# A change to a kernel

A Trainium2 kernel in raw Bass. Each change is traced through the code before it is run; then its result is given, and at the end why.

## The inputs

From the reference program:

~~~python
D_MODEL = 1024
BATCH = 1
SEQ = 128
DEPTH = 2
DEC_BATCH = 1
DEC_SEQ = 256
PAST_LEN = 128
GRID_W = 64
EPS = 1e-6
NEG_BIG = -1e30
ATTN_QBLK = 128
A_HEADS = 4
A_DIM = 32
ROPE_BASE = 10000.0
B_HEADS = 4
B_DK = 64
B_DV = 64
B_CHUNK = 32
C_HEADS = 4
C_DIM = 64
NA_WIN_H = 8
NA_WIN_W = 16
NA_QW = 16
NA_KW = NA_QW + NA_WIN_W
D_GROUPS = 4
D_GROUP_DIM = 64
A_W = A_HEADS * 2 * A_DIM
B_KW = B_HEADS * B_DK
B_VW = B_HEADS * B_DV
C_W = C_HEADS * C_DIM
D_W = D_GROUPS * D_GROUP_DIM
MIX_W = A_W + B_VW + C_W + D_W
PROJ_SPLITS = (A_W, A_W, A_W, B_KW, B_KW, B_KW, B_VW, B_VW, C_W, C_W, C_W, D_W)
PROJ_W = 3 * A_W + 3 * B_KW + 2 * B_VW + 3 * C_W + D_W
N_EXPERTS = 16
N_GROUPS = 4
TOP_K = 2
D_EXPERT = 512
kernel_name = "hybrid_dit_prefix_step"
_drawn_inputs = setup_inputs
def setup_inputs(seed: int = 0) -> dict:
    key = jax.random.key(seed)
    ks = jax.random.split(key, 26)
    f32 = jnp.float32
    nrm = lambda k, shape, s: jax.random.normal(k, shape, f32) * s
    return {
        "x_prompt": nrm(ks[0], (BATCH, SEQ, D_MODEL), 1.0),
        "x_sample": nrm(ks[1], (DEC_BATCH, DEC_SEQ, D_MODEL), 1.0),
        "cache_diff_k": nrm(ks[2], (DEC_BATCH, DEPTH, A_HEADS, PAST_LEN, 2 * A_DIM), 1.0),
        "cache_diff_v": nrm(ks[3], (DEC_BATCH, DEPTH, A_HEADS, PAST_LEN, 2 * A_DIM), 1.0),
        "cache_na_k": nrm(ks[4], (DEC_BATCH, DEPTH, C_HEADS, PAST_LEN, C_DIM), 1.0),
        "cache_na_v": nrm(ks[5], (DEC_BATCH, DEPTH, C_HEADS, PAST_LEN, C_DIM), 1.0),
        "state_hgrn": nrm(ks[6], (DEC_BATCH, DEPTH, 2, B_HEADS, B_DK, B_DV), 0.5),
        "c": nrm(ks[7], (DEC_BATCH, D_MODEL), 1.0),
        "c_ctx": nrm(ks[8], (D_MODEL,), 1.0),
        "norm1_g": 1.0 + nrm(ks[9], (DEPTH, D_MODEL), 0.05),
        "norm2_g": 1.0 + nrm(ks[10], (DEPTH, D_MODEL), 0.05),
        "ada_w": nrm(ks[11], (DEPTH, D_MODEL, 6 * D_MODEL), 0.5 * D_MODEL ** -0.5),
        "ada_b": nrm(ks[12], (DEPTH, 6 * D_MODEL), 0.02),
        "w_in": nrm(ks[13], (DEPTH, D_MODEL, PROJ_W), D_MODEL ** -0.5),
        "w_out": nrm(ks[14], (DEPTH, MIX_W, D_MODEL), MIX_W ** -0.5),
        "diff_lambda": nrm(ks[15], (DEPTH, 4, A_DIM), 0.1),
        "diff_subln_g": 1.0 + nrm(ks[16], (DEPTH, 2 * A_DIM), 0.05),
        "hgrn_lb_logits": nrm(ks[17], (DEPTH, 2, B_KW), 0.5),
        "hgrn_norm_g": 1.0 + nrm(ks[18], (DEPTH, B_DV), 0.05),
        "na_rpb": nrm(ks[19], (DEPTH, C_HEADS, 2 * NA_WIN_H - 1, 2 * NA_WIN_W - 1), 0.5),
        "router_w": nrm(ks[20], (D_MODEL, N_EXPERTS), D_MODEL ** -0.5),
        "router_b": nrm(ks[21], (N_EXPERTS,), 0.01),
        "moe_w_gate": nrm(ks[22], (DEPTH, N_EXPERTS, D_MODEL, D_EXPERT), D_MODEL ** -0.5),
        "moe_w_up": nrm(ks[23], (DEPTH, N_EXPERTS, D_MODEL, D_EXPERT), D_MODEL ** -0.5),
        "moe_w_down": nrm(ks[24], (DEPTH, N_EXPERTS, D_EXPERT, D_MODEL), D_EXPERT ** -0.5),
        "final_norm_g": 1.0 + nrm(ks[25], (D_MODEL,), 0.05),
    }
def setup_inputs(seed=0):
    import zlib
    import numpy as np
    out = dict(_drawn_inputs(seed))
    spreads = {}
    factors = {'state_hgrn': 8.0, 'hgrn_norm_g': 4.049}
    for name, (base, spread) in spreads.items():
        noise = np.random.default_rng([zlib.crc32(name.encode()), seed]).standard_normal(out[name].shape)
        drawn = base * np.exp(spread * noise) if base else spread * noise
        out[name] = __import__('jax').numpy.asarray(drawn.astype(out[name].dtype))
    for name, factor in factors.items():
        out[name] = (out[name] * factor).astype(out[name].dtype)
    return out
~~~

## The kernel

This version passes the check below. Parts that the changes do not touch are left out, as marked.

~~~python
import math
from contextlib import ExitStack
import numpy as np
import concourse.bass as bass
from concourse import mybir
F32 = mybir.dt.float32
U32 = mybir.dt.uint32
ALU = mybir.AluOpType
ACT = mybir.ActivationFunctionType
AX = mybir.AxisListType.X
P = 128
D = 1024
KC = D // P
L = 2
NT = 3
T = NT * P
# ... lines 17 to 20 left out
NE = 16
FE = 512
FC = FE // P
BANKS = 8
# ... lines 25 to 37 left out
EXP_PER_BODY = 4
CAP = 96
SMALL = 64
FIXED = 2
CAPS = [CAP, CAP, SMALL, CAP] + [SMALL, CAP, SMALL, CAP] * 2 + [SMALL] * 4
RANKS = NE - FIXED
NLARGE = CAPS[FIXED:].count(CAP)
RANK_OF = [CAPS[FIXED:at].count(CAPS[at]) + (0 if CAPS[at] == CAP else NLARGE) for at in range(FIXED, NE)]
MAXOV = 9
QT = 32
NOWHERE = 1 << 20
EMPTY = 1024
EJOBS = ["xt0", "xt1", "zt", "a", "dn0", "dn1", "u"]
NBODY = NE // EXP_PER_BODY
LATE = 2
# ... lines 53 to 58 stand in the diff
def use_of(kind, i, es):
    if isinstance(i, int):
        return uses_before(kind, i * EXP_PER_BODY + es)
    per_body = uses_before(kind, 2 * EXP_PER_BODY) - uses_before(kind, EXP_PER_BODY)
    return i * per_body + (uses_before(kind, EXP_PER_BODY + es) - per_body)
def cap_of(i, es):
    return CAPS[i * EXP_PER_BODY + es] if isinstance(i, int) else CAPS[EXP_PER_BODY + es]
# ... lines 66 to 109 left out
    kind = what[0]
    if kind in ("cq", "ck", "cvdu"):
# ... lines 112 to 151 left out
        for job in layer_jobs(l):
# ... lines 153 to 160 left out
        for b, kind in enumerate(EJOBS):
# ... lines 162 to 166 left out
        for n_cm, kind in enumerate(("xt0", "xt1", "a", "u", "zt", "dn0")):
# ... lines 168 to 171 left out
def hybrid_step(nc, x_prompt, x_sample, cache_diff_k, cache_diff_v, cache_na_k, cache_na_v, state_hgrn, ada_w, ada_b,
# ... lines 173 to 176 left out
    with ExitStack() as ctx:
        def sb(name, shape, dt=F32):
            return ctx.enter_context(nc.sbuf_tensor(name, shape, dt))
        def sem(name):
            return ctx.enter_context(nc.semaphore(name))
# ... lines 182 to 184 left out
        gate = sb("gate", [P, 2, D])
        big = sb("big", [P, 7168])
        dbuf = sb("dbuf", [P, 2 * DCOLS])
        bbuf = sb("bbuf", [P, 3852])
# ... lines 189 to 200 left out
        lst = sb("lst", [P, NE, 4], U32)
        lsto = sb("lsto", [P, 4], U32)
# ... lines 203 to 208 left out
        ps = ctx.enter_context(nc.psum_tensor("ps", [P, BANKS, 512], F32))
        def carve(buf, at, *shape):
            names = "abcde"[:len(shape)]
            v = buf[:, at:at + int(np.prod(shape))]
            if len(shape) == 1:
                return v
            return v.rearrange(f"p ({' '.join(names)}) -> p {' '.join(names)}", **dict(zip(names, shape)))
# ... lines 216 to 225 left out
        cqT = carve(big, NT * PTOK, HP, T)
        ckT = carve(big, NT * PTOK + HP * T, HP, 4 * P)
        xn = carve(big, 0, NT, D)
        htok = carve(big, 0, NT, D)
        xov = carve(big, 0, D)
        ybuf = carve(big, NT * D, 2, D)
        sS = carve(big, NT * D + 2 * D, FE)
        zb = carve(big, NT * D + 2 * D + FE, FE)
        sU = carve(big, NT * D + 2 * D + 2 * FE, FE)
# ... lines 235 to 237 left out
            return v.rearrange("p (q c) -> p q c", c=FC)
        def hidden_half(t, b):
            return htok[:, t, :].rearrange("p (k q a) -> p q k a", k=KC, q=KC)[:, 4 * b:4 * b + 4]
        def by_row(v):
            return v.rearrange("p (q a k) -> p q k a", q=4, k=KC)
# ... lines 243 to 248 stand in the diff
        C2 = carve(bbuf, 3 * HP * T, HP, NT, 258)
        inplace = carve(bbuf, 20 * P, 2 * NT, CAP)
        record = carve(bbuf, 20 * P + 2 * NT * CAP, 2 * NT, 3, NE)
        moved_lists = carve(bbuf, 0, RANKS, 3, RANKS)
        lists = carve(bbuf, 3 * RANKS * RANKS, 3 * NE)
        picked = carve(bbuf, 3 * RANKS * RANKS + 3 * NE, RANKS, 3)
# ... lines 255 to 277 left out
        rows = rtmp[:, :]
# ... lines 279 to 329 left out
        def rtr(*shape):
            v = carve(attT[:, :, :].rearrange("p a b -> p (a b)"), rtr_at[0], *shape)
            rtr_at[0] += int(np.prod(shape))
            return v
# ... lines 334 to 337 left out
        logit, score, selv = rtr(NT, NE), rtr(NT, NE), rtr(NT, NE)
        eqv, oh1, oh2, rest, slotc = (rtr(NT * 4, 4) for _ in range(5))
        both, tmp3 = strided(oh1, 0, [NT * NE, 2], [NE, NT], [1, NE]), rtr(2, NT, NE)
        slotf = rtr(NT, 2)
        place6, kept = rtr(2 * NT), rtr(2 * NT)
        tokf = rtr(NT)
        posn, selm = rtr(NT, NE), rtr(NT, NE)
        cnt, novv, pin, pexc, ex2 = (rtr(NE) for _ in range(5))
        above_at = rtr_at[0]
        above = rtr(RANKS, RANKS)
        perm_at = rtr_at[0]
        perm = rtr(RANKS, RANKS)
        mat, mat2 = (carve(attT[:, :, :].rearrange("p a b -> p (a b)"), at, MAXOV, NE) for at in (above_at, perm_at))
        key, erank, over, order, is_late = rtr(RANKS), rtr(NE), rtr(NE), rtr(RANKS), rtr(NE)
        oeid, orow = rtr(MAXOV), rtr(MAXOV)
        m1, m2, gsc, gsel = (rtr(NT * 4) for _ in range(4))
# ... lines 354 to 359 stand in the diff
        d_x, d_const, d_par, d_row, d_out = (sem(n) for n in ("x_landed", "consts_landed", "params_landed", "rows_landed", "outputs_stored"))
        d_st, d_y = sem("scan_states_stored"), sem("y_stored")
        d_tabs, d_nk = sem("masks_and_records_landed"), sem("new_keys_stored")
# ... lines 363 to 378 stand in the diff
        skew = nc.dram_tensor("skew_rows", (L * H * RPB_H, GRID_W, RPER), F32, kind="Internal").ap()
        d_cache, d_state, d_bias, d_fin = (sem(n) for n in ("cache_landed", "state_landed", "bias_landed", "final_gain_landed"))
        ch_dve, ch_act, ch_pool = (sem(n) for n in ("vector_step", "scalar_step", "pool_step"))
        s_expc, s_sc, s_lbl, s_lbe = (sem(n) for n in ("exp_c_ready", "silu_c_ready", "init_exponents_ready", "init_exps_ready"))
        s_ss, s_xn = (sem(n) for n in ("sumsq_ready", "xnorm_ready"))
        s_mod, s_e, s_f, s_lf = (sem(n) for n in ("modulation_ready", "exp_z_ready", "forget_ready", "log_forget_ready"))
        s_diff, s_dec, s_X = (sem(n) for n in ("exponents_ready", "decays_ready", "operands_ready"))
        s_rope, s_bias, s_mx, s_pr, s_w = (sem(n) for n in ("rope_done", "bias_masked", "neg_max_ready", "c_latent_probs_ready", "weights_ready"))
        s_pss, s_psd, s_post = (sem(n) for n in ("sub_meansq_ready", "sub_deviations_ready", "subnorm_ready"))
        s_rows, s_half, s_up = sem("modulation_blocks_read"), sem("up_halves_copied"), sem("up_halves_added")
        s_yh = sem("result_halves_copied")
        s_diag, s_sq, s_rstd = sem("gate_diagonals_ready"), sem("head_squares_ready"), sem("head_rstd_ready")
        s_x, s_rl, s_re, s_y = (sem(n) for n in ("residual_done", "logits_ready", "router_exp_ready", "result_ready"))
        def bank(job, i=0):
            b, nth = place[job]
            return b, nth + i
        def begin(pe, job, i=0):
# ... lines 396 to 401 left out
        def ready(eng, job, i=0):
            b, nth = bank(job, i)
            eng.wait_ge(full[b], nth)
            return ps[:, b, :]
        def moved(eng, job, i=0):
            b, nth = bank(job, i)
            eng.wait_ge(free[b], nth)
        def release(eng, ins, job, i=0):
            b, nth = bank(job, i)
            ins.then_inc(free[b], 1)
            eng.wait_ge(free[b], nth)
# ... lines 413 to 418 left out
        def block_read(sp, blk):
            if blk[0] == "ada":
                sp.wait_ge(s_rows, MOD_ORDER.index(blk[1:]) + 1)
# ... lines 422 to 443 left out
        def product_of(l, i, es):
            kind = "u" if cap_of(i, es) == CAP else "a"
            return (kind, l), use_of(kind, i, es)
        def queue_place(kind, e):
            return next(q for q in range(3 * NE) if queued(q) == (kind, e))
        def exponents(eng, step, l, u):
            t, hp = UNITS[u]
            c2, out = C2[:, hp, t, :], dec[u % 2]
            for n, m in enumerate(LEVELS):
# ... lines 453 to 455 left out
                step(eng.tensor_tensor(strided(out, n * 2 * P + P + m, [-P, 2], [M, nb], [1, m]), right, ref, ALU.subtract))
                step(eng.tensor_tensor(strided(out, n * 2 * P, [P, 2], [M, nb], [1, m]), ref, left, ALU.subtract))
            at = NLEV * 2 * P
            step(eng.tensor_copy(out[:, at:at + P], c2[:, 1:129]))
            step(eng.tensor_copy(out[:, at + 3 * P:at + 4 * P], c2[:, 129:257]))
            step(eng.tensor_scalar(out[:, at + P:at + 2 * P], c2[:, 129:257], -1.0, c2[:, 257:258], ALU.mult, ALU.add))
# ... lines 462 to 469 stand in the diff
        def stored(eng, l, i, c):
            n = 16 * ((NE - LATE) // 2 * l + c // 2)
            if isinstance(i, int):
                if n + 16 * (EXP_PER_BODY // 2) * i > 0:
                    eng.wait_ge(d_sc[c % 2], n + 16 * (EXP_PER_BODY // 2) * i)
            else:
                eng.wait_ge(d_sc[c % 2], i * (16 * (EXP_PER_BODY // 2)) + n)
        block = ctx.enter_context(nc.Block())
        @block.sync
        def _(sp):
            sp.dma_start(par[:, :], params).then_inc(d_par, 16)
            def overflow_weights(l):
                o_ = ov[l]
                sp.wait_ge(s_nov, l + 1)
                n_ov = sp.value_load(ovt[0:1, 0:1], min_val=0, max_val=MAXOV)
                with sp.If(n_ov > 0):
                    for q in range(3, ESLOTS):
                        blk = ("expert", l, q)
                        sp.wait_ge(landed[SLOT_OF[blk]], 16 * NTH[blk])
                    sp.wait_ge(o_["table_ready"], 1)
                    with sp.Fori(0, n_ov) as r:
# ... lines 491 to 495 left out
                        sp.wait_ge(o_["tensor"], 4 * r + 4)
                        sp.sem_inc(sync_passed, 1)
# ... lines 498 to 500 left out
            def expert_block(l, j, landed_):
                kind_, e_ = queued(j)
                view, kc = {"a": (moe_w_gate, KC), "u": (moe_w_up, KC), "dn1": (moe_w_down, FC)}[kind_]
                if e_ >= FIXED:
                    if (l, e_) not in held:
                        if e_ == FIXED:
                            sp.wait_ge(s_order, l + 1)
# ... lines 508 to 511 left out
            for l in range(L):
                for i_n, blk in enumerate(ISSUE[l]):
# ... lines 514 to 522 left out
                    elif kind == "expert":
                        if j == HELD[l]:
                            sp.wait_ge(d_g[0], 16 * (NE // 2 * l + 1))
                        if j < ESLOTS and n >= SLOTS - 1:
                            if n == SLOTS + 1:
                                ready(sp, ("wo", l, 1, NT - 1))
                            else:
                                ready(sp, ("ao", l, len(ATT) - 1))
                                ready(sp, ("bo", l, NT - 1))
# ... lines 532 to 534 left out
                    else:
                        src = (w_in if kind == "win" else w_out)[l, :, j * 512:(j + 1) * 512]
                        sp.dma_start(slot_of(n).rearrange("p (k n) -> p k n", k=KC),
                                     src.rearrange("(k p) n -> p k n", p=P)).then_inc(landed[n], 16)
                moved(sp, ("lst", l))
                sp.wait_ge(s_late, l + 1)
                for s in range(2):
                    for b in range(2):
                        moved(sp, ("gbc", l, 1, s, b))
                for b in range(2):
# ... lines 545 to 551 stand in the diff
            sp.wait_ge(d_y, 16 * NT)
            sp.wait_ge(d_out, 16 * 3 * L)
            sp.wait_ge(d_nk, 16 * L)
        @block.gpsimd
        def _(pool):
            n_pool = [0]
            def step(ins):
                n_pool[0] += 1
                ins.then_inc(ch_pool, 1)
                pool.wait_ge(ch_pool, n_pool[0])
# ... lines 562 to 572 left out
            for l in range(L):
# ... lines 574 to 603 left out
                if l == 0:
                    for rows_, src in ((yrow[0:2 * P], x_prompt[0]), (yrow[2 * P:2 * T], x_sample[0])):
                        pool.dma_start(rows_.rearrange("(p k) d -> p k d", k=2),
                                       src.unsqueeze(1).broadcast_to([src.shape[0], 2, D])).then_inc(d_init, 16)
# ... lines 608 to 661 left out
                def gather(e):
                    cap = CAPS[e]
# ... lines 664 to 671 left out
                with pool.If(n_ov > 0):
                    pool.dma_start(table.rearrange("(p r) w -> p (r w)", p=P), slots0[:, 0:4 * NE * NT]).then_inc(o_["table_cleared"], 16)
                    pool.wait_ge(o_["table_cleared"], 16)
                    pool.wait_ge(o_["slots_ready"], 1)
                    for t in range(NT):
                        for k in range(2):
                            pool.indirect_dma_start(table, bass.IndirectOffsetOnAxis(slotu[:, t, k:k + 1], 0), pay[:, t, k, :],
                                                    None).then_inc(o_["slots_scattered"], 16)
                    pool.wait_ge(o_["slots_scattered"], 16 * 2 * NT)
                    pool.wait_ge(o_["table_ready"], 1)
                    with pool.Fori(0, n_ov) as r:
                        row = pool.value_load(ovt[0:1, bass.ds(r + (1 + MAXOV), 1)], min_val=0, max_val=(NE - 1) * T + 3 * CAP)
                        pool.dma_start(lsto[0:CAP, :], table[bass.ds(row, CAP)]).then_inc(o_["list_landed"], 16)
                        pool.wait_ge(o_["list_landed"], 16 * r + 16)
                        pool.sem_inc(pool_passed, 1)
                        pool.indirect_dma_start(xov[0:CAP, :], None, hrow, bass.IndirectOffsetOnAxis(lsto[0:CAP, 0:1], 0)).then_inc(o_["gathered"], 16)
                        pool.wait_ge(o_["vector"], 4 * r + 4)
                        pool.sem_inc(pool_passed, 1)
                        pool.indirect_dma_start(yrow, bass.IndirectOffsetOnAxis(lsto[0:CAP, 1:2], 0), ybuf[0:CAP, 0, :], None,
                                                bounds_check=2 * T - 1, oob_is_err=False).then_inc(o_["stored"], 16)
                        pool.wait_ge(o_["stored"], 16 * r + 16)
                        pool.sem_inc(pool_passed, 1)
                for e in range(NE + 1):
                    if e + 2 < NE:
                        ready(pool, ("xt1", l), e)
                        if e + 2 == FIXED:
                            pool.wait_ge(s_perm, l + 1)
                        gather(e + 2)
                    if l == 0 and e == 1:
# ... lines 701 to 716 stand in the diff
        @block.scalar
        def _(act):
            n_act = [0]
            def step(ins):
                n_act[0] += 1
                ins.then_inc(ch_act, 1)
                act.wait_ge(ch_act, n_act[0])
            def apart(ins):
                n_act[0] += 1
                ins.then_inc(ch_act, 1)
            def settled():
                act.wait_ge(ch_act, n_act[0])
            def squares_of(n, t):
                if n:
                    act.wait_ge(s_x, NT * (n - 1) + t + 1)
                elif t == 0:
# ... lines 733 to 735 left out
                act.activation(rs[:, t:t + 1], ss[:, t:t + 1], ACT.Sqrt, scale=1.0 / D, bias=eps).then_inc(s_ss, 1)
# ... lines 737 to 747 left out
            def rows_out(q, rows=rows):
                if q:
                    ready(act, ("mod", q - 1))
                act.wait_ge(s_rows, 4 * (q + 1))
                act.activation(rows, ps[:, MOD_BANK, :], ACT.Copy).then_inc(free[MOD_BANK], 1)
# ... lines 753 to 787 left out
            act.activation(e1, par_c, ACT.Exp, scale=-1.0).then_inc(s_expc, 1)
            for l in range(L):
# ... lines 790 to 800 left out
                act.activation(E, Z, ACT.Exp, scale=-1.0).then_inc(s_e, 1)
# ... lines 802 to 839 left out
                def attend(i):
                    if i < len(ATT):
# ... lines 842 to 849 left out
                        else:
                            scale = 32 ** -0.5 if m == "A" else 64 ** -0.5
# ... lines 852 to 915 left out
                act.activation(score, logit, ACT.Exp, scale=-1.0).then_inc(s_re, 1)
# ... lines 917 to 922 left out
                def expert(i, es, first=False, last=False, next_=True):
                    e = i * EXP_PER_BODY + es
                    if not last:
                        p = ready(act, ("a", l), e)
                        if not first:
                            moved(act, *product_of(l, i, es - 1))
                        if cap_of(i, es) == CAP:
                            act.activation(by_chunk(sS)[0:CAP], in_rows(p)[0:CAP], ACT.Silu)
                            release(act, act.activation(by_chunk(sU)[2 * QT:CAP], in_rows(p)[CAP:P], ACT.Copy), ("a", l), e)
                        else:
                            act.activation(by_chunk(sS)[0:SMALL], in_rows(p)[SMALL:P], ACT.Silu).then_inc(s_silu, 1)
                    if not first and (last or next_):
                        p, cap = ready(act, ("zt", l), e - 1), cap_of(i, es - 1)
                        release(act, act.activation(last_products if last else products_turned(cap), turned_rows(p, cap), ACT.Copy), ("zt", l), e - 1)
                    if next_:
                        turned_out(e + 1, (es + 1) % 2, cap_of(i, es + 1))
# ... lines 939 to 961 stand in the diff
                with act.If(n_ov > 0):
                    with act.Fori(0, n_ov) as r:
                        act.wait_ge(o_["tensor"], 4 * r + 2)
                        act.activation(sS[0:CAP], ps[0:CAP, 2, :], ACT.Silu).then_inc(o_["scalar"], 1)
                        act.wait_ge(o_["stored"], 16 * r + 16)
                if AHEAD[l]:
                    rows_out(group(*AHEAD[l][-1]), rows2)
                turned_out(0, 0, CAPS[0])
                for e in range(EXP_PER_BODY):
                    expert(0, e, first=(e == 0))
                with act.Fori(1, NBODY - 1) as i:
                    for e in range(EXP_PER_BODY):
                        expert(i, e)
                for e in range(EXP_PER_BODY):
                    expert(NBODY - 1, e, next_=(e < EXP_PER_BODY - 1))
                expert(NBODY, 0, last=True, next_=False)
            sum_squares(2 * L)
        @block.vector
        def _(dve):
            n_dve = [0]
            def step(ins):
                n_dve[0] += 1
                ins.then_inc(ch_dve, 1)
                dve.wait_ge(ch_dve, n_dve[0])
            def apart(ins):
                n_dve[0] += 1
                ins.then_inc(ch_dve, 1)
            def settled():
                dve.wait_ge(ch_dve, n_dve[0])
# ... lines 991 to 1123 left out
            for l in range(L):
# ... lines 1125 to 1172 left out
                def attend(i):
                    if i < len(ATT):
# ... lines 1175 to 1187 left out
                        else:
                            nm = 2 if m == "A" else 1
                            scale = 32 ** -0.5 if m == "A" else 64 ** -0.5
# ... lines 1191 to 1194 left out
                            dve.tensor_scalar(nmx[:, i % 2, 0:nm], mx[:, i % 2, 0:nm], -scale, None, ALU.mult).then_inc(s_mx, 1)
# ... lines 1196 to 1330 left out
                dve.tensor_scalar(lst[0:CAP, 0:FIXED, 0], p[0:CAP, 0:FIXED], float(EMPTY), None, ALU.add).then_inc(s_lst, 1)
                release(dve, dve.tensor_copy(lists[0:CAP], p[0:CAP, 0:3 * NE]), ("lst", l))
# ... lines 1333 to 1339 left out
                step(dve.tensor_scalar(lst[0:CAP, 0:FIXED, 1], lists[0:CAP, NE:NE + FIXED], float(EMPTY), None, ALU.add))
                dve.tensor_copy(lst[0:CAP, 0:FIXED, 2].bitcast(F32), lists[0:CAP, 2 * NE:2 * NE + FIXED]).then_inc(s_lst, 1)
                def in_order():
# ... lines 1343 to 1348 left out
                                           strided(perm[0:CAP], 0, [RANKS, RANKS], [0, 3], [1, RANKS]), ALU.mult))
                    step(dve.tensor_reduce(picked[0:CAP], moved_lists[0:CAP], AX, ALU.add))
                    step(dve.tensor_scalar(lst[0:CAP, FIXED:NE, 0:2], picked[0:CAP, :, 0:2], float(EMPTY), None, ALU.add))
                    dve.tensor_copy(lst[0:CAP, FIXED:NE, 2].bitcast(F32), picked[0:CAP, :, 2]).then_inc(s_perm, 1)
                    dve.wait_ge(s_perm, l + 1)
# ... lines 1354 to 1359 stand in the diff
                        turned_out(e + 1, (es + 1) % 2, cap_of(i, es + 1))
                    else:
                        p, cap = ready(dve, ("zt", l), e - 1), cap_of(i, es - 1)
                        release(dve, dve.tensor_copy(products_turned(cap), turned_rows(p, cap)), ("zt", l), e - 1)
                    if cap_of(i, es) == SMALL:
                        p = ready(dve, ("a", l), e)
                        dve.wait_ge(s_silu, use_of("small", i, es) + uses_before("small", NE) * l + 1)
                        ready(dve, ("zt", l), e - 1)
                        out, silu = (v.rearrange("p (c q) -> p c q", c=FC)[0:SMALL] for v in (zb, sS))
                        release(dve, dve.scalar_tensor_tensor(out=out, in0=silu, scalar=gate_of(e)[0:SMALL], in1=p.rearrange("p (q c) -> p c q", c=FC)[0:SMALL],
                                                              op0=ALU.mult, op1=ALU.mult), ("a", l), e)
                    else:
                        n_u = use_of("u", i, es)
                        p = ready(dve, ("u", l), n_u)
                        dve.wait_ge(s_half, n_u + uses_before("u", NE) * l + 1)
                        dve.tensor_tensor(sU.rearrange("p (c q) -> p c q", c=FC)[0:2 * QT], sU.rearrange("p (c q) -> p c q", c=FC)[0:2 * QT],
                                          p.rearrange("p (q c) -> p c q", c=FC)[0:2 * QT], ALU.add).then_inc(s_up, 1)
                        dve.wait_ge(s_up, n_u + uses_before("u", NE) * l + 1)
# ... lines 1378 to 1391 stand in the diff
                with dve.If(n_ov > 0):
                    n_own = [0]
                    def own(ins):
                        n_own[0] += 1
                        ins.then_inc(o_["vector_step"], 1)
                        dve.wait_ge(o_["vector_step"], n_own[0])
# ... lines 1398 to 1402 left out
                    dve.tensor_copy(slotu[:, :, :], slotf).then_inc(o_["slots_ready"], 1)
                    own(dve.tensor_tensor(pexc, pin, novv, ALU.subtract))
# ... lines 1405 to 1420 left out
                    dve.tensor_copy(ovt[0:1, 1 + MAXOV:1 + 2 * MAXOV], orow[0:1, :]).then_inc(o_["table_ready"], 1)
                    dve.wait_ge(o_["slots_ready"], 1)
                    dve.wait_ge(o_["table_ready"], 1)
                    with dve.Fori(0, n_ov) as r:
                        def sub(ins, n):
                            ins.then_inc(o_["vector"], 1)
                            dve.wait_ge(o_["vector"], 4 * r + n)
                        dve.wait_ge(o_["tensor"], 4 * r + 1)
                        sub(dve.tensor_copy(hTg[:, 0, :, :].rearrange("p (a b) c -> p a (b c)", a=2), ps[:, 0:2, 0:4 * CAP]), 1)
                        dve.wait_ge(o_["tensor"], 4 * r + 2)
                        dve.wait_ge(o_["scalar"], r + 1)
                        sub(dve.scalar_tensor_tensor(out=by_chunk(zb)[0:CAP], in0=in_rows(sS)[0:CAP], scalar=lsto[0:CAP, 2:3].bitcast(F32),
                                                     in1=in_rows(ps[:, 3, :])[0:CAP],
# ... lines 1434 to 1445 stand in the diff
                step(dve.tensor_tensor(tmp3, both, is_late.unsqueeze(1).unsqueeze(1).broadcast_to([P, 2, NT, NE]), ALU.mult))
                step(dve.tensor_reduce(kept, tmp3.rearrange("p k t e -> p (k t) e"), AX, ALU.add))
                step(dve.scalar_tensor_tensor(out=kept, in0=place6, scalar=float(CAPS[-1]), in1=kept, op0=ALU.is_lt, op1=ALU.mult))
                dve.tensor_scalar(kept, kept, -1.0, 1.0, ALU.mult, ALU.add).then_inc(s_late, 1)
                for j in range(LATE):
                    for t in range(NT):
                        apart(dve.tensor_scalar(tokf[SMALL * j:SMALL * (j + 1), t:t + 1], lst[0:SMALL, NE - LATE + j, 0:1],
                                                -float(P * t), None, ALU.add))
                settled()
                step(dve.tensor_tensor(late, places.unsqueeze(1).broadcast_to([P, NT, P]), tokf.unsqueeze(2).broadcast_to([P, NT, P]),
                                       ALU.is_equal))
                for e in range(EXP_PER_BODY):
                    expert(0, e, first=(e == 0))
# ... lines 1459 to 1493 stand in the diff
                        release(dve, dve.tensor_tensor(xs, xs, p, ALU.add), job)
                    dve.engine_nop().then_inc(s_x, 1)
# ... lines 1496 to 1511 stand in the diff
                    normalize(2 * l + 2, t)
        @block.tensor
        def _(pe):
            def slot(l, kind, j):
                blk = (kind, l, j)
                pe.wait_ge(landed[SLOT_OF[blk]], 16 * NTH[blk])
                return ring[:, SLOT_OF[blk], :].rearrange("p (k n) -> p k n", k=KC)
            def fill(ins, job, i=0):
                ins.then_inc(full[bank(job, i)[0]], 1)
# ... lines 1521 to 1524 left out
            def keep_running(n, b=MOD_BANK):
                for _ in range(n):
                    pe.matmul(ps[:, b, :], ident, dftl[:, 0, :], start=True, stop=True)
# ... lines 1528 to 1570 left out
            for l in range(L):
# ... lines 1572 to 1843 left out
                def turn_rows(i, es):
                    pe.wait_ge(d_g[es % 2], i * (16 * EXP_PER_BODY // 2) + 16 * (NE // 2 * l + es // 2 + 1))
# ... lines 1846 to 1849 left out
                def expert(i, es, first=False, last=False, next_=True):
# ... lines 1851 to 1903 left out
                    if not first and before_large:
                        n_dn = use_of("dn1", i, es - 1)
# ... lines 1906 to 1914 left out
                with pe.If(n_ov > 0):
# ... lines 1916 to 1919 left out
                    with pe.Fori(0, n_ov) as r:
# ... lines 1921 to 1929 left out
                        matmuls(ps[0:CAP, 3, :], [(hTg[:, 0, k, :], wu[:, k, :]) for k in range(KC)]).then_inc(o_["tensor"], 1)
# ... lines 1931 to 1935 left out
                        for b in range(2):
                            ins = matmuls(ps[0:CAP, 5 + b, :], [(zTg[:, f, :], wd[:, f, b * 512:(b + 1) * 512]) for f in range(FC)])
                        ins.then_inc(o_["tensor"], 1)
                        pe.wait_ge(o_["vector"], 4 * r + 4)
                    pe.wait_ge(o_["blocks_again"], 48)
# ... lines 1941 to 1944 left out
                    mod_turn(group(*AHEAD[l][-1]), rows2)
                for e in range(EXP_PER_BODY):
                    expert(0, e, first=(e == 0))
                with pe.Fori(1, NBODY - 1) as i:
                    for e in range(EXP_PER_BODY):
                        expert(i, e)
# ... lines 1951 to 1965 stand in the diff
    def dft(n):
        ang = 2 * np.pi * (np.outer(np.arange(n), np.arange(n)) % n) / n
        return np.cos(ang), np.sin(ang)
    parts = [np.eye(P)]
    c, s = dft(P)
    parts.append(np.concatenate([c, s], 1) / math.sqrt(P))
    c, s = dft(2 * P)
    parts.append((np.concatenate([c, s], 1) / math.sqrt(2 * P)).reshape(2, P, 512).transpose(1, 0, 2))
    c, s = dft(64)
    parts += [np.kron(np.eye(2), c) / 8.0, -np.kron(np.eye(2), s) / 8.0]
# ... lines 1976 to 1979 left out
    parts.append(np.repeat(cos, 2, -1).reshape(2, P, 32).transpose(1, 0, 2))
    parts.append(sin.reshape(2, P, 16).transpose(1, 0, 2))
# ... lines 1982 to 1987 left out
    parts.append(np.tile(np.array([4.0, 3.0, 2.0, 1.0]), (P, 1)))
    parts.append(np.triu(np.ones((P, P)), 1))
    parts += [np.tile(v.astype(np.float64), (P, 1)) for v in (np.arange(NE), np.arange(NE) * T, np.arange(MAXOV))]
    parts.append((np.arange(P)[:, None] % 32 == np.arange(NE)[None]).astype(np.float64))
    parts.append(np.full((P, 1), EPS))
    parts.append(np.tile(np.arange(P, dtype=np.float64), (P, 1)))
    token = np.arange(T).reshape(NT, P)
    parts.append(np.stack([np.stack([token - EMPTY, 2 * token + k - EMPTY], -1) for k in range(2)]).transpose(2, 0, 1, 3))
    parts.append(np.tile(np.array(RANK_OF, np.float64), (P, 1)))
# ... lines 1997 to 2041 left out
~~~

## The check

Each version is built for the chip and then run in the instruction-level simulator with its race detector on. The run must end, and the outputs must be finite and agree with the reference within bounds. A version can fail by a data race, a semaphore race, a deadlock, NaN or inf, wrong values, a read of memory that it has not written, or a refusal by the build. The simulator fills memory that was never written with NaN and refuses most reads of bytes that still belong to an earlier tile.

## Change 1, to the kernel above

~~~diff
--- before.py
+++ after.py
@@ -53,6 +53,8 @@
 assert sorted(RANK_OF) == list(range(RANKS)) and RANK_OF[-LATE:] == list(range(RANKS - LATE, RANKS))
 LARGE_ONLY = ("u", "dn1")
 def uses_before(kind, e):
+    if kind == "gate_rows":
+        return sum(1 if c == CAP else 2 for c in CAPS[:e])
     if kind == "small":
         return sum(c == SMALL for c in CAPS[:e])
     return sum(c == CAP for c in CAPS[:e]) if kind in LARGE_ONLY else e
@@ -243,6 +245,7 @@
         yr = [carve(buf, 0, NT, D) for buf in (big, bbuf)]
         late = carve(bbuf, NT * D, NT, P)
         fin = ring[:, SLOTS - 1, 0:D]
+        gate_rows = [carve(bbuf, 2 * D, D), carve(big, 2 * NT * D, D)]
         junk = carve(big, 2 * NT * D, D)
         qT = carve(bbuf, 0, HP, T)
         kT = carve(bbuf, HP * T, 2, HP, T)
@@ -354,6 +357,7 @@
         gm = rtr(NT)
         den = rtr(NT)
         gates = rtr(NT, NE)
+        sample_row, sample_half = rtr(NE), rtr(NE)
         full = [sem(f"bank{b}_filled") for b in range(BANKS)]
         free = [sem(f"bank{b}_read_out") for b in range(BANKS)]
         landed = [sem(f"slot{s}_landed") for s in range(ESLOTS)]
@@ -363,16 +367,16 @@
         d_skew = sem("skew_rows_written")
         d_hrow = sem("hidden_rows_stored")
         s_inpl, s_lst = sem("slot_columns_ready"), sem("slot_lists_ready")
-        d_yr = [sem(f"expert_rows_landed{t}") for t in range(NT)]
+        d_yr = [[sem(f"expert_rows_landed{t}_{k}") for k in range(2)] for t in range(NT)]
         d_g = [sem(f"gathered{i}") for i in range(2)]
         d_sc = [sem(f"expert_rows_stored{i}") for i in range(2)]
         s_sel, s_nov = (sem(n) for n in ("choices_ready", "overflow_count_ready"))
         s_order, s_perm, s_silu = (sem(n) for n in ("expert_order_ready", "ordered_lists_ready", "small_silu_ready"))
-        s_late, s_kept, d_init = sem("late_rows_known"), sem("rows_of_kept_picks"), sem("expert_rows_first_written")
-        s_fold, s_sum, s_px = sem("late_rows_gated"), sem("picks_summed"), sem("picks_added_to_residual")
+        s_late, d_init = sem("late_rows_known"), sem("expert_rows_first_written")
+        s_fold, s_rows_out, s_grow = sem("late_rows_gated"), sem("expert_rows_gated"), sem("gates_of_rows_ready")
         sync_passed, pool_passed = sem("sync_passed"), sem("pool_passed")
         ov = [{k: sem(f"ov{l}_{k}") for k in ("weights_landed", "tensor", "vector", "scalar", "list_landed", "gathered", "stored",
-                                        "table_cleared", "slots_scattered", "blocks_again", "slots_ready", "table_ready", "vector_step")} for l in range(L)]
+                                        "table_cleared", "slots_scattered", "blocks_again", "slots_ready", "table_ready", "vector_step", "gate_step")} for l in range(L)]
         table = nc.dram_tensor("slot_table", (NE * T, 4), U32, kind="Internal").ap()
         hrow = nc.dram_tensor("hidden_rows", (T, D), F32, kind="Internal").ap()
         yrow = nc.dram_tensor("expert_rows", (2 * T, D), F32, kind="Internal").ap()
@@ -462,8 +466,6 @@
             step(eng.tensor_scalar(out[:, at + 2 * P:at + 3 * P], c2[:, 1:129], -1.0, c2[:, 128:129], ALU.mult, ALU.add))
             eng.tensor_copy(out[:, at + 4 * P:at + 4 * P + 2], strided(c2, 128, [129, 2])).then_inc(s_diff, 1)
             eng.wait_ge(s_diff, l * len(UNITS) + u + 1)
-        def late_rows(s):
-            return ybuf[:, s, :]
         def gate_of(e):
             at = slice(e, e + 1) if isinstance(e, int) else bass.ds(e, 1)
             return lst[:, at, 2].bitcast(F32)
@@ -545,7 +547,7 @@
                     sp.wait_ge(d_sc[b], 16 * ((NE - LATE) // 2) * (l + 1))
                 for t in range(NT):
                     for k in range(2):
-                        sp.dma_start(yr[k][:, t, :], yrow.rearrange("(t p k) d -> t k p d", t=NT, k=2)[t, k]).then_inc(d_yr[t], 16)
+                        sp.dma_start(yr[k][:, t, :], yrow.rearrange("(t p k) d -> t k p d", t=NT, k=2)[t, k]).then_inc(d_yr[t][k], 16)
             for t in range(NT):
                 sp.wait_ge(s_y, t + 1)
                 sp.dma_start(y_sample[0, (t - 1) * P:t * P] if t else y_prompt[0], xn[:, t, :]).then_inc(d_y, 16)
@@ -701,16 +703,12 @@
                         pool.wait_ge(d_init, 32)
                     if 0 < e <= NE - LATE:
                         cap = CAPS[e - 1]
-                        moved(pool, ("dn0", l), e - 1)
                         if cap == CAP:
-                            moved(pool, ("dn1", l), uses_before("dn1", e - 1))
+                            pool.wait_ge(s_rows_out, uses_before("dn1", NE) * l + uses_before("dn1", e))
+                        else:
+                            moved(pool, ("dn0", l), e - 1)
                         pool.indirect_dma_start(yrow, bass.IndirectOffsetOnAxis(lst[0:cap, e - 1, 1:2], 0), ybuf[0:cap, (e - 1) % 2, :], None,
                                                 bounds_check=2 * T - 1, oob_is_err=False).then_inc(d_sc[(e - 1) % 2], 16)
-                for t in range(NT - 1):
-                    y = yr[0][:, t, :]
-                    pool.wait_ge(s_sum, NT * l + t + 1)
-                    step(pool.tensor_tensor(y, y, gate[:, min(t, 1), :], ALU.mult))
-                    pool.tensor_tensor(x[:, t, :], x[:, t, :], y, ALU.add).then_inc(s_px, 1)
                 if l == L - 1:
                     pool.dma_start(fin, final_norm_g.partition_broadcast(P)).then_inc(d_fin, 16)
             pool.wait_ge(d_st, 16 * HP * 2 * L)
@@ -939,23 +937,13 @@
                     if not last and cap_of(i, es) == CAP:
                         p = ready(act, ("u", l), use_of("u", i, es))
                         act.activation(by_chunk(sU)[0:2 * QT], in_rows(p)[2 * QT:P], ACT.Copy).then_inc(s_half, 1)
-                    if not first and next_:
+                    if not first and next_ and cap_of(i, es - 1) == CAP:
                         p = ready(act, ("dn0", l), e - 1)
                         stored(act, l, i, es - 1)
-                        if cap_of(i, es - 1) == CAP:
-                            act.activation(ybuf[0:CAP, (es - 1) % 2, 0:512], p[0:CAP], ACT.Copy)
-                            release(act, act.activation(ybuf[2 * QT:CAP, (es - 1) % 2, 512:1024], p[CAP:P], ACT.Copy), ("dn0", l), e - 1)
-                        else:
-                            act.activation(ybuf[0:SMALL, (es - 1) % 2, 0:512], p[0:SMALL], ACT.Copy)
-                            release(act, act.activation(ybuf[0:SMALL, (es - 1) % 2, 512:1024], p[SMALL:P], ACT.Copy), ("dn0", l), e - 1)
+                        act.activation(ybuf[0:CAP, (es - 1) % 2, 0:512], p[0:CAP], ACT.Copy)
+                        release(act, act.activation(ybuf[2 * QT:CAP, (es - 1) % 2, 512:1024], p[CAP:P], ACT.Copy), ("dn0", l), e - 1)
                     if last:
                         act.activation(rneg[:, 0, :], eps, ACT.Sqrt)
-                        act.wait_ge(s_late, l + 1)
-                        for t in range(NT):
-                            first_picks(t)
-                def first_picks(t):
-                    act.wait_ge(d_yr[t], 32 * (l + 1))
-                    act.activation(yr[0][:, t, :], yr[0][:, t, :], ACT.Copy, scale=kept[:, t:t + 1]).then_inc(s_kept, 1)
                 o_ = ov[l]
                 act.wait_ge(s_nov, l + 1)
                 n_ov = act.value_load(ovt[0:1, 0:1], min_val=0, max_val=MAXOV)
@@ -1354,6 +1342,26 @@
                 def turned_out(e, at, cap):
                     p = ready(dve, ("xt0", l), e)
                     release(dve, dve.tensor_copy(rows_turned(at, cap)[:, 0:4, :], turned_rows(p, cap)), ("xt0", l), e)
+                def rows_out(i, es):
+                    e, cap, y = i * EXP_PER_BODY + es, cap_of(i, es), ybuf[:, es % 2, :]
+                    g = gate_rows[0]
+                    gate_rows_of(i, es, g)
+                    if cap == CAP:
+                        n_dn = use_of("dn1", i, es)
+                        p = ready(dve, ("dn1", l), n_dn)
+                        stored(dve, l, i, es)
+                        half = y[0:2 * QT, 512:1024]
+                        dve.tensor_copy(half, p[2 * QT:P]).then_inc(s_yh, 1)
+                        dve.wait_ge(s_yh, n_dn + uses_before("dn1", NE) * l + 1)
+                        release(dve, dve.tensor_tensor(half, half, p[0:2 * QT], ALU.add), ("dn1", l), n_dn)
+                        moved(dve, ("dn0", l), e)
+                        dve.tensor_tensor(y[0:CAP], y[0:CAP], g[0:CAP], ALU.mult).then_inc(s_rows_out, 1)
+                        dve.wait_ge(s_rows_out, n_dn + uses_before("dn1", NE) * l + 1)
+                    else:
+                        p = ready(dve, ("dn0", l), e)
+                        stored(dve, l, i, es)
+                        dve.tensor_tensor(y[0:SMALL, 0:512], p[0:SMALL], g[0:SMALL, 0:512], ALU.mult)
+                        release(dve, dve.tensor_tensor(y[0:SMALL, 512:D], p[SMALL:P], g[SMALL:P, 512:D], ALU.mult), ("dn0", l), e)
                 def expert(i, es, first=False, next_=True):
                     e = i * EXP_PER_BODY + es
                     if next_:
@@ -1378,14 +1386,20 @@
                         moved(dve, ("a", l), e)
                         release(dve, dve.scalar_tensor_tensor(out=zb[0:CAP], in0=sS[0:CAP], scalar=gate_of(e)[0:CAP], in1=sU[0:CAP],
                                                               op0=ALU.mult, op1=ALU.mult), ("u", l), n_u)
-                    if not first and cap_of(i, es - 1) == CAP:
-                        n_dn = use_of("dn1", i, es - 1)
-                        p = ready(dve, ("dn1", l), n_dn)
-                        stored(dve, l, i, es - 1)
-                        half = ybuf[0:2 * QT, (es - 1) % 2, 512:1024]
-                        dve.tensor_copy(half, p[2 * QT:P]).then_inc(s_yh, 1)
-                        dve.wait_ge(s_yh, n_dn + uses_before("dn1", NE) * l + 1)
-                        release(dve, dve.tensor_tensor(half, half, p[0:2 * QT], ALU.add), ("dn1", l), n_dn)
+                    if not first and next_:
+                        rows_out(i, es - 1)
+                def gate_rows_of(i, es, buf):
+                    e, cap = i * EXP_PER_BODY + es, cap_of(i, es)
+                    parts = ((slice(0, CAP), slice(0, D)),) if cap == CAP else ((slice(0, SMALL), slice(0, 512)), (slice(SMALL, P), slice(512, D)))
+                    for r, c in parts:
+                        rows = sample_row if cap == CAP else sample_half
+                        dve.scalar_tensor_tensor(out=buf[r, c], in0=gate[r, 1, c], scalar=rows[r, slice(e, e + 1) if isinstance(e, int) else bass.ds(e, 1)],
+                                                 in1=gate[r, 0, c], op0=ALU.mult, op1=ALU.add).then_inc(s_grow, 1)
+                    dve.wait_ge(s_grow, use_of("gate_rows", i, es) + (uses_before("gate_rows", NE) * l + len(parts)))
+                for s in range(2):
+                    for b in range(2):
+                        moved(dve, ("gbc", l, 1, s, b))
+                step(dve.tensor_tensor(gate[:, 1, :], gate[:, 1, :], gate[:, 0, :], ALU.subtract))
                 o_ = ov[l]
                 dve.wait_ge(s_nov, l + 1)
                 n_ov = dve.value_load(ovt[0:1, 0:1], min_val=0, max_val=MAXOV)
@@ -1434,12 +1448,22 @@
                                                      op0=ALU.mult, op1=ALU.mult), 2)
                         dve.wait_ge(o_["tensor"], 4 * r + 3)
                         sub(dve.tensor_copy(zTg.rearrange("p a b -> p (a b)"), ps[:, 4, 0:FC * CAP]), 3)
+                        own_row = dve.tensor_scalar(sample_row[0:CAP, 0:1], lsto[0:CAP, 0:1], float(P), None, ALU.is_ge)
+                        own_row.then_inc(o_["gate_step"], 1)
+                        dve.wait_ge(o_["gate_step"], 2 * r + 1)
+                        dve.scalar_tensor_tensor(out=gate_rows[0][0:CAP], in0=gate[0:CAP, 1, :], scalar=sample_row[0:CAP, 0:1],
+                                                 in1=gate[0:CAP, 0, :], op0=ALU.mult, op1=ALU.add).then_inc(o_["gate_step"], 1)
+                        dve.wait_ge(o_["gate_step"], 2 * r + 2)
                         dve.wait_ge(o_["tensor"], 4 * r + 4)
-                        sub(dve.tensor_copy(ybuf[0:CAP, 0, :], ps[0:CAP, 5:7, :].rearrange("p a b -> p (a b)")), 4)
+                        sub(dve.tensor_tensor(ybuf[0:CAP, 0, :], ps[0:CAP, 5:7, :].rearrange("p a b -> p (a b)"), gate_rows[0][0:CAP], ALU.mult), 4)
                         dve.wait_ge(o_["stored"], 16 * r + 16)
                 dve.wait_ge(s_lst, 2 * l + 2)
                 turned_out(0, 0, CAPS[0])
                 in_order()
+                apart(dve.tensor_scalar(sample_row[0:CAP], lst[0:CAP, :, 0], float(P), None, ALU.is_ge))
+                for r in (slice(0, SMALL), slice(SMALL, P)):
+                    apart(dve.tensor_scalar(sample_half[r], lst[0:SMALL, :, 0], float(P), None, ALU.is_ge))
+                settled()
                 if AHEAD[l]:
                     modulation(group(*AHEAD[l][-1]))
                 step(dve.tensor_scalar(is_late, erank, float(RANKS - LATE), None, ALU.is_ge))
@@ -1459,35 +1483,28 @@
                 with dve.Fori(1, NBODY - 1) as i:
                     for e in range(EXP_PER_BODY):
                         expert(i, e)
-                def summed(t):
-                    dve.wait_ge(s_kept, NT * l + t + 1)
-                    y = yr[0][:, t, :]
-                    dve.scalar_tensor_tensor(out=y, in0=yr[1][:, t, :], scalar=kept[:, NT + t:NT + t + 1], in1=y, op0=ALU.mult,
-                                             op1=ALU.add).then_inc(s_sum, 1)
-                    dve.wait_ge(s_sum, NT * l + t + 1)
-                def gated_rows(j):
+                def added(t, k):
+                    dve.wait_ge(d_yr[t][k], 16 * (l + 1))
+                    step(dve.scalar_tensor_tensor(out=x[:, t, :], in0=yr[k][:, t, :], scalar=kept[:, NT * k + t:NT * k + t + 1], in1=x[:, t, :],
+                                                  op0=ALU.mult, op1=ALU.add))
+                def late_rows(j):
                     job, n = (("dn0", l), NE - 2) if j == 0 else (("dnz", l), 0)
+                    gate_rows_of(NBODY - 1, EXP_PER_BODY - 2 + j, gate_rows[1])
                     p, r = ready(dve, job, n), slice(SMALL * j, SMALL * (j + 1))
-                    for s in range(2):
-                        for b in range(2):
-                            h = slice(SMALL * b, SMALL * (b + 1))
-                            c = slice(512 * b, 512 * (b + 1))
-                            if j == 0 and b == 0:
-                                dve.wait_ge(d_sc[s], 16 * ((NE - LATE) // 2) * (l + 1))
-                            ins = dve.tensor_tensor(late_rows(s)[r, c], p[h], gate[h, s, c], ALU.mult)
-                            if 2 * s + b == 3:
-                                release(dve, ins, job, n)
-                            elif j == 0:
-                                step(ins)
-                            else:
-                                ins.then_inc(s_fold, 1)
-                def added(t):
-                    y = yr[0][:, t, :]
-                    step(dve.tensor_tensor(y, y, gate[:, min(t, 1), :], ALU.mult))
-                    step(dve.tensor_tensor(x[:, t, :], x[:, t, :], y, ALU.add))
+                    if j == 0:
+                        dve.wait_ge(d_sc[0], 16 * ((NE - LATE) // 2) * (l + 1))
+                    for b in range(2):
+                        h, c = slice(SMALL * b, SMALL * (b + 1)), slice(512 * b, 512 * (b + 1))
+                        ins = dve.tensor_tensor(ybuf[r, 0, c], p[h], gate_rows[1][h, c], ALU.mult)
+                        if b == 1:
+                            release(dve, ins, job, n)
+                        elif j == 0:
+                            apart(ins)
+                        else:
+                            ins.then_inc(s_fold, 1)
+                    if j == 0:
+                        settled()
                 def completed(t):
-                    if t < NT - 1:
-                        dve.wait_ge(s_px, (NT - 1) * l + t + 1)
                     for b in range(2):
                         job, xs = ("cm", l, t, b), x[:, t, b * 512:(b + 1) * 512]
                         p = ready(dve, job)
@@ -1496,16 +1513,15 @@
                     dve.wait_ge(s_x, NT * (2 * l + 1) + t + 1)
                 for e in range(EXP_PER_BODY):
                     expert(NBODY - 1, e, next_=(e < EXP_PER_BODY - 1))
-                for s in range(2):
-                    for b in range(2):
-                        moved(dve, ("gbc", l, 1, s, b))
-                gated_rows(0)
-                summed(0)
-                gated_rows(1)
-                summed(1)
+                late_rows(0)
+                added(0, 0)
+                added(0, 1)
+                late_rows(1)
+                added(1, 0)
+                added(1, 1)
                 completed(0)
-                summed(2)
-                added(2)
+                added(2, 0)
+                added(2, 1)
                 completed(1)
                 completed(2)
                 for t in range(NT):
@@ -1951,15 +1967,14 @@
                 for e in range(EXP_PER_BODY):
                     expert(NBODY - 1, e, next_=(e < EXP_PER_BODY - 1))
                 expert(NBODY, 0, last=True, next_=False)
+                pe.wait_ge(s_fold, l + 1)
                 for t in range(NT):
                     for b in range(2):
-                        job, s = ("cm", l, t, b), min(t, 1)
+                        job = ("cm", l, t, b)
                         p = begin(pe, job)
-                        if t == 0 or (t, b) == (1, 0):
-                            pe.wait_ge(s_fold, 3 * l + 2 * s + b + 1)
-                        if (t, b) == (1, 1):
+                        if (t, b) == (0, 1):
                             moved(pe, ("dnz", l))
-                        fill(pe.matmul(p, late[:, t, :], late_rows(s)[:, b * 512:(b + 1) * 512], start=True, stop=True), job)
+                        fill(pe.matmul(p, late[:, t, :], ybuf[:, 0, b * 512:(b + 1) * 512], start=True, stop=True), job)
                 if l < L - 1:
                     keep_running(9)
 def constants():
~~~

### Trace

1. The diff, in order.
- `uses_before` gains `"gate_rows"`: 1 for a large expert, 2 for a small one.
- `gate_rows` takes bbuf columns 2048..3072 and big columns 6144..7168.
- `sample_row` and `sample_half` are added in attT.
- `d_yr` splits per (t, k). `s_kept`, `s_sum` and `s_px` go. `s_rows_out`, `s_grow` and `gate_step` arrive.
- Pool: a large scatter waits on `s_rows_out`. The `s_sum` waits and the x additions are removed in front of the `fin` load.
- Scalar: small copies out of dn0 and `first_picks` are removed.
- Vector: `rows_out`, `gate_rows_of`, gate[:,1] turned into a difference, gated overflow rows, new `added` and `late_rows`.
- Tensor: one `s_fold` wait, and the cm matmuls all read `ybuf[:, 0]`.

2. Does the `s_grow` count hold? CAPS is L L S L, S L S L, S L S L, S S S S, so the bodies use 5, 6, 6 and 8, 25 per layer. Dynamic i=1, es=-1 gives 6 + (4 - 6) = 4, which is `uses_before("gate_rows", 3)`. i=2 gives 10 = 5+2+1+2. Experts 0..13 pass through `rows_out` and 14 and 15 through `late_rows`, so 25 increments are made. The count agrees.

3. Do large scatters wait for the right product? For expert e-1, pool waits for `uses_before("dn1", e)`, which includes expert e-1. Vector waits for `n_dn + 1`, the same number. Expert 3 (i=1, es=-1) needs 3 on pool; vector has n_dn = 2, so 3. Before the multiply, `moved(dve, ("dn0", l), e)` covers both scalar copies, and `s_yh` and the dn1 release cover the other half. All 96 rows are written first.

4. Is ybuf reused safely? Expert 3 waits through `stored` for n = 16*(7l - 1) + 32 = 16*(7l+1) on `d_sc[1]`, expert 1's scatter. For small experts vector alone writes, after its own `stored`, and pool waits for dn0 moved. `late_rows(0)` waits for `d_sc[0]` at 112(l+1): experts 0,2,..,12 are seven. Columns of slot 0 are free then.

5. Values: gate0 + sample*(gate1 - gate0) with sample = (token >= 128) matches the old `min(t, 1)`. For small experts the second half uses partitions 64..127 of `sample_half`, `gate` and `g`, with output at 0..63 taken from `p[SMALL:P]`. Late rows 64..127 read `p[h]` and `gate_rows[1][h]` on the same h. The picks are scaled by `kept` only, and x receives gated rows. The algebra holds.

6. New operands: `lst[..., 0]` is u32 compared with 128.0 into fp32, on vector, after `in_order()` has written ranks FIXED..15. The overflow pass writes its own `sample_row` column and waits for `gate_step` 2r+1, then 2r+2, and the main mask overwrites it afterwards. Each `tensor_tensor` takes at most one input from PSUM. All are legal.

7. Overlaps. `gate_rows[0]` covers part of `inplace` (2560..3136), whose list product is in PSUM before vector copies `lists`, and all of `yr[1][:, 2, :]`. SP loads the latter after `d_sc[1]` reaches 112(l+1): expert 13's scatter, after vector's release of dn0 13, the last reader of `gate_rows[0]`. Closed. `gate_rows[1]` covers sU (6144..6656), last used by expert 11. What lies at `last_products` is left out.

8. Could the earlier `moved(dve, ("gbc", l, 1, s, b))` hang? It now stands before the overflow. The producer of gbc is in left-out lines; no printed line gives a cycle.

9. `d_yr[t][k]` gets one DMA of 16 per layer and is waited for at 16(l+1). `kept` is written by vector, and later vector steps with waits stand between that write and `added`. Tensor waits for `s_fold` l+1, incremented by the first half of `late_rows(1)`; the second half releases dnz, which (0, 1) waits for. Both halves are covered.

10. The removed pool block had waits. Before, pool met `s_sum` NT*l + 2 before issuing `pool.dma_start(fin, ...)`. `summed(1)` followed `gated_rows(1)`, which needed dnz, the product of expert 15. So every expert matmul had ended before `fin = ring[:, SLOTS - 1, 0:D]` was written. Which wait carries this now?

11. Pool's final trips in layer 1: e=13 does `ready xt1 13`, gather(15) and scatter of 12. e=14 waits for dn0 13 moved and scatters 13. e=15 and e=16 fail both `e + 2 < NE` and `e <= 14`, so nothing is waited for. `fin` is issued at once.

12. What is known at dn0 13 moved? Vector releases it in `rows_out(3, 1)`, called inside expert 14 after expert 14's product. Gate and up weights of 14 have been used. The down weights of 14 and all three blocks of 15 may still be unread by tensor. Their DMA on sync may even still be landing.

13. Is slot SLOTS-1 one of those? `j < ESLOTS and n >= SLOTS - 1`, together with `n == SLOTS + 1`, shows that expert blocks occupy slots from SLOTS-1 up to at least SLOTS+1, so it is an expert slot. There are 48 blocks per layer, and the last occupant of each slot is among the late blocks. A 16 KiB block limits the number of slots, so the last four or so blocks cover much of the ring. With 8 slots in turn they would be slots 4..7, and SLOTS-1 would be 5 if SLOTS were 6. `SLOT_OF` and the constants are left out, so the exact occupant is not proven. The Trainium skill's DMA page says that ordering has to come from semaphore waits; queue position on pool orders nothing against tensor reads.

14. Weighing: counts, values and ybuf reuse close. The exposed place is the final-gain load into a ring slot, whose `s_sum` guard left with the pool additions. If the down block of expert 14 or a block of expert 15 sits there, the write is unordered with tensor's read, and the detector should report it on any schedule. The forecast is a data race on `ring[:, SLOTS - 1]`, with doubt only about the occupant.

Verdict before the run: it fails with a data race (chance of passing: 32 in 100).

### Result

The version passed the check. It also gave the right result on a Trainium2 chip.

## Why change 1 passed

A near version failed with a data race:

~~~text
RaceCondition: Single-core race (core 0)
READ(bbuf) without proper synchronization with prior op WRITE(bbuf) which is DVE instruction #626, but this READ is only synchronized with DVE instructions through #625.
Prior Instruction I-4863 : DVE TensorScalarPtr out=[dt.float32@bbuf_set+2048:[[3852, 64], [1, 512]]] in=[dt.float32@gate_set+1024:[[2048, 64], [1, 512]], dt.float32@attT_set:R[DVE_tmp_4868][[1536, 64], [1, 1]], dt.float32@gate_set:[[2048, 64], [1, 512]]] op0=AluOpType.mult reverse0=False op1=AluOpType.add reverse1=False apply_transpose=False is_tensor_scalar_addr=False is_scalar_tensor_tensor=True is_tensor_tensor_scan=False negate_second_output=False  update:S[vector_step]++1
[cut]
~~~

From that version to this one:

~~~diff
--- before.py
+++ after.py
@@ -54,4 +54,6 @@
 LARGE_ONLY = ("u", "dn1")
 def uses_before(kind, e):
+    if kind == "gate_rows":
+        return sum(1 if c == CAP else 2 for c in CAPS[:e])
     if kind == "small":
         return sum(c == SMALL for c in CAPS[:e])
@@ -372,5 +374,5 @@
         s_order, s_perm, s_silu = (sem(n) for n in ("expert_order_ready", "ordered_lists_ready", "small_silu_ready"))
         s_late, d_init = sem("late_rows_known"), sem("expert_rows_first_written")
-        s_fold, s_rows_out, s_roots = sem("late_rows_gated"), sem("expert_rows_gated"), sem("inverse_roots_ready")
+        s_fold, s_rows_out, s_grow = sem("late_rows_gated"), sem("expert_rows_gated"), sem("gates_of_rows_ready")
         sync_passed, pool_passed = sem("sync_passed"), sem("pool_passed")
         ov = [{k: sem(f"ov{l}_{k}") for k in ("weights_landed", "tensor", "vector", "scalar", "list_landed", "gathered", "stored",
@@ -1344,5 +1346,5 @@
                     e, cap, y = i * EXP_PER_BODY + es, cap_of(i, es), ybuf[:, es % 2, :]
                     g = gate_rows[0]
-                    gate_rows_of(e, cap, g)
+                    gate_rows_of(i, es, g)
                     if cap == CAP:
                         n_dn = use_of("dn1", i, es)
@@ -1387,14 +1389,12 @@
                     if not first and next_:
                         rows_out(i, es - 1)
-                def gate_rows_of(e, cap, buf, rows_of_sample=None):
-                    for r, c in ((slice(0, CAP), slice(0, D)),) if cap == CAP else \
-                            ((slice(0, SMALL), slice(0, 512)), (slice(SMALL, P), slice(512, D))):
-                        if rows_of_sample is None:
-                            scalar = (sample_row if cap == CAP else sample_half)[r, slice(e, e + 1) if isinstance(e, int) else bass.ds(e, 1)]
-                        else:
-                            scalar = rows_of_sample[r]
-                        apart(dve.scalar_tensor_tensor(out=buf[r, c], in0=gate[r, 1, c], scalar=scalar, in1=gate[r, 0, c],
-                                                       op0=ALU.mult, op1=ALU.add))
-                    settled()
+                def gate_rows_of(i, es, buf):
+                    e, cap = i * EXP_PER_BODY + es, cap_of(i, es)
+                    parts = ((slice(0, CAP), slice(0, D)),) if cap == CAP else ((slice(0, SMALL), slice(0, 512)), (slice(SMALL, P), slice(512, D)))
+                    for r, c in parts:
+                        rows = sample_row if cap == CAP else sample_half
+                        dve.scalar_tensor_tensor(out=buf[r, c], in0=gate[r, 1, c], scalar=rows[r, slice(e, e + 1) if isinstance(e, int) else bass.ds(e, 1)],
+                                                 in1=gate[r, 0, c], op0=ALU.mult, op1=ALU.add).then_inc(s_grow, 1)
+                    dve.wait_ge(s_grow, use_of("gate_rows", i, es) + (uses_before("gate_rows", NE) * l + len(parts)))
                 for s in range(2):
                     for b in range(2):
@@ -1490,5 +1490,5 @@
                 def late_rows(j):
                     job, n = (("dn0", l), NE - 2) if j == 0 else (("dnz", l), 0)
-                    gate_rows_of(NE - 2 + j, SMALL, gate_rows[1])
+                    gate_rows_of(NBODY - 1, EXP_PER_BODY - 2 + j, gate_rows[1])
                     p, r = ready(dve, job, n), slice(SMALL * j, SMALL * (j + 1))
                     if j == 0:
~~~

The easiest place to break is the read of `gate_rows[0]` straight after Vector writes it, inside `dve.Fori(1, NBODY - 1)`. The line that keeps it right is `dve.wait_ge(s_grow, use_of("gate_rows", i, es) + (uses_before("gate_rows", NE) * l + len(parts)))`. Its target moves with the loop register: for es=0 in layer 0 it is 5+2=7 at i=1 and 13 at i=2, and each trip adds 6 increments.

The near version used `apart(...)` and `settled()` instead. `n_dve` is a Python counter that advances once, when the body is written, so the wait is a constant. A later trip finds `vector_step` already past it. The message shows this: the write is a 64-row, 512-column half in bbuf at 2048, with a register-indexed scalar and `update:S[vector_step]++1`. The following read is synchronized only through #625, while the write is #626. The reader is likely the first-half multiply in `rows_out`, and the trip likely i=2; the message names neither.

The deciding rule is that a wait in a runtime loop for work of the same trip, on a semaphore that only rises, needs a target that advances per trip. It comes from the code and the message. The Trainium skill's VectorE page adds that the DRAIN does not make a same-engine read after write safe. The near version was not run on a chip as far as shown.

The trace in hindsight. Steps 13 and 14 went wrong. Step 10 rightly saw that the `s_sum` waits before `pool.dma_start(fin, ...)` had gone, and steps 11 and 12 follow the printed code. Step 13 then set "8 slots in turn" and "5 if SLOTS were 6", values that nothing printed supports. Step 14 turned this into "should report it on any schedule". The printed `for q in range(3, ESLOTS)` with `SLOT_OF[blk]` shows slots being assigned by a table. It does not show that `SLOTS - 1` holds one of the last blocks, and four late blocks need not cover every slot. The passing run reports no such race. The printed lines do not show what keeps the write to `fin` apart from the last ring reads, so the trace had only an open question.

Step 2 recounted correctly (25 per layer, 4 at i=1, 10 at i=2). It did not say why the added wait needs a register-dependent target, or that `settled()` would be stale in this loop. That was the real risk and the printed `n_dve[0]` in `settled` shows it. No false count was found in steps 3 to 9.

To carry over. When an operation and its same-engine wait are placed inside a runtime loop, check that the wait target depends on the loop register and matches the increments of each trip. A removed wait makes a data race only once the remaining code is shown to leave a conflicting access unordered.
